# A change to a kernel

A Trainium2 kernel in Tile. Each change is traced through the code before it is run; then its result is given, and at the end why.

## The inputs

From the reference program:

~~~python
D_MODEL = 1024
BATCH = 1
SEQ = 1024
DEPTH = 2
GRID_W = 64
CHUNK = 128
Q_BLOCK = 128
D_A = D_MODEL // 2
H_A = 8
HD_A = D_A // H_A
D_B = D_MODEL // 2
HEAD_DIM = 64
H_B = D_B // HEAD_DIM
KV_HEADS = 2
Q_PER_KV = H_B // KV_HEADS
D_KV = KV_HEADS * HEAD_DIM
ROPE_AXIS_DIM = HEAD_DIM // 2
ROPE_THETA = 10000.0
EPS = 1e-6
SPLITS = (D_A, D_A, D_A, D_B, D_KV, D_KV, D_B)
D_IN = sum(SPLITS)
D_MIX = D_A + D_B
DEPTH_2 = 1
N_MIXERS = 4
NORM_EPS = 1e-6
GLA_HEADS = 4
GLA_DK = D_MODEL // 2
GLA_DV = D_MODEL
GLA_RANK = 16
GLA_TAU = 16.0
GLA_CHUNK = 64
GLA_IN = 2 * GLA_DK + 2 * GLA_DV + GLA_RANK
RWKV_HEAD = 64
RWKV_HEADS = D_MODEL // RWKV_HEAD
RWKV_DECAY_RANK = 64
RWKV_A_RANK = 64
RWKV_GATE_RANK = 128
RWKV_GN_EPS = 64e-5
RWKV_SHIFT_MIXES = 6
SB_HEADS = 16
SB_HEAD_DIM = D_MODEL // SB_HEADS
SB_BLOCK = 128
ML_HEADS = 4
ML_DK = D_MODEL // 2
ML_DV = D_MODEL
ML_CHUNK = 64
ML_IN = 2 * ML_DK + 2 * ML_DV + 2 * ML_HEADS
FFN_DIM = 2816
CONV_WIDTH = 3
def setup_inputs(seed=0):
    out = dict(first_inputs(seed))
    for name, value in second_inputs(seed + 1).items():
        if name != "x":
            out[name + "_2"] = value
    return out
def setup_inputs(seed=0):
    import zlib
    import numpy as np
    out = dict(_drawn_inputs(seed))
    spreads = {}
    factors = {'ln_a_b': 2.915,
     'q_norm_g': 8.0,
     'k_norm_g': 8.0,
     'l0_norm1_2': 3.939,
     'l0_gla_b_alpha_2': 3.648,
     'l0_gla_out_norm_2': 8.0,
     'l0_norm2_2': 6.1,
     'l0_ffn_conv_b_2': 6.28,
     'final_norm_2': 2.891}
    for name, (base, spread) in spreads.items():
        noise = np.random.default_rng([zlib.crc32(name.encode()), seed]).standard_normal(out[name].shape)
        drawn = base * np.exp(spread * noise) if base else spread * noise
        out[name] = jnp.asarray(drawn.astype(out[name].dtype))
    for name, factor in factors.items():
        out[name] = (out[name] * factor).astype(out[name].dtype)
    return out
~~~

## The kernel

This version passes the check below. Parts that the changes do not touch are left out, as marked.

~~~python
from contextlib import ExitStack
import numpy as np
import concourse.bass as bass
import concourse.tile as tile
from concourse import mybir
F32 = mybir.dt.float32
F32R = mybir.dt.float32r
U32 = mybir.dt.uint32
AF = mybir.ActivationFunctionType
ALU = mybir.AluOpType
AX = mybir.AxisListType
PSUM = bass.MemoryType.PSUM
DRAM = bass.MemoryType.DRAM
EPS = 1e-6
NT = 8
KT = 8
FT = 22
N_WARM = 20
def build(tc, a):
    nc = tc.nc
    seq = [0]
    def T(pool, shape, tag, dt=F32, bufs=None):
        seq[0] += 1
        return pool.tile(shape, dt, tag=tag, name=f"{tag}_{seq[0]}", bufs=bufs)
    def opened(stack, name, side="left"):
        return stack.enter_context(tc.tile_pool(name=name, bufs=1, side=side, reuse_waits="tile"))
    def opened_psum(stack, name):
        return stack.enter_context(tc.tile_pool(name=name, bufs=1, space=PSUM, reuse_waits="tile"))
    def tt(out, in0, in1, op, eng=None):
        (eng or nc.vector).tensor_tensor(out=out, in0=in0, in1=in1, op=op)
    def stt(out, in0, scalar, in1, op0, op1):
        nc.vector.scalar_tensor_tensor(out=out, in0=in0, scalar=scalar, in1=in1, op0=op0, op1=op1)
    def mm(out, lhsT, rhs, start, stop):
        nc.tensor.matmul(out, lhsT, rhs, start=start, stop=stop)
    def act(out, in_, func, **kw):
        nc.scalar.activation(out=out, in_=in_, func=func, **kw)
    def load(out, in_):
        nc.sync.dma_start(out=out, in_=in_)
    def split(hi, lo, src, on_act=False):
        if on_act:
            nc.scalar.copy(hi, src)
        else:
            nc.vector.tensor_copy(hi, src)
        tt(lo, src, hi, ALU.subtract)
    top = ExitStack()
    top.enter_context(tc.manual_schedule(engines={mybir.EngineType.PE}))
    cst = opened(top, "cst")
    dram = top.enter_context(tc.tile_pool(name="dram", bufs=1, space=DRAM))
    ident = T(cst, [128, 128], "ident")
    load(ident, a["cst"][:, 0:128])
    identr = T(cst, [128, 128], "identr", F32R)
    nc.vector.tensor_copy(identr, ident)
    nhalf = T(cst, [128, 8], "nhalf")
    nc.vector.memset(nhalf, -0.5)
    def rstd_of(ss, n=1):
        v = T(cst, [128, n], f"ve{n}", bufs=4)
        nc.vector.tensor_scalar(out=v, in0=ss, scalar1=EPS, scalar2=None, op0=ALU.add)
        r = T(cst, [128, n], f"rs{n}", bufs=4)
        tt(r, v, nhalf[:, 0:n], ALU.pow, nc.gpsimd)
        return r
    def bcast(p, src, n, tag, bufs=1):
        t = T(p, [128, n], tag, bufs=bufs)
        load(t, src.broadcast_to([128, n]))
        return t
    xpool = opened(top, "xpool")
    def big(dt=F32R):
        return T(xpool, [128, 8192], "X", dt, bufs=2)
    def hT_half():
        return big().rearrange("p (s k t) -> p s k t", s=2, k=KT)
    class Weights:
        def __init__(self, names, p, p5, n5):
            self.p, self.p5, self.n5 = p, p5, n5
            self.chunks = [a[m][i] for m in names for i in range(a[m].shape[0])]
            self.done = []
            self.at = 0
        def get(self, n=1, ahead=4, on_act=False):
            i, self.at = self.at, self.at + n
            self.fill(ahead, on_act)
            return self.done[i:i + n]
        def fill(self, ahead, on_act=False):
            while len(self.done) < min(self.at + ahead, len(self.chunks)):
                i = len(self.done)
                raw = T(self.p, [128, 1024], "raw", bufs=2)
                load(raw, self.chunks[i])
                if i < self.n5 and (i - self.n5) % 8 > 2:
                    w = T(self.p5, [128, 2, 1024], "w5", F32R, bufs=5)
                else:
                    w = T(self.p, [128, 2, 1024], "w", F32R, bufs=3)
                split(w[:, 0], w[:, 1], raw, on_act)
                self.done.append(w)
    def to_T(src, dst, c0, ps_pool, n, k0=0):
        for j in range(0, n, 4):
            ps = T(ps_pool, [128, 4, 128], "tr", bufs=2)
            for k in range(4):
                nc.tensor.transpose(ps[:, k], src[:, (j + k) * 128:(j + k + 1) * 128], ident)
            split(dst[:, 0, k0 + j:k0 + j + 4, c0:c0 + 128],
                  dst[:, 1, k0 + j:k0 + j + 4, c0:c0 + 128], ps, on_act=True)
    def norm_scale(xt, xn, g):
        ss = T(cst, [128, 1], "ss", bufs=4)
        act(xn, xt, AF.Square, scale=1.0 / 32, accum_out=ss)
        r = rstd_of(ss)
        stt(xn, xt, r, g, ALU.mult, ALU.mult)
    def steps3(ps, L, R, ks, first, last):
        for k in ks:
            mm(ps, L(k, 0), R(k, 0), k == first, False)
            mm(ps, L(k, 0), R(k, 1), False, False)
            mm(ps, L(k, 1), R(k, 0), False, k == last)
    def mm3(ps, L, R, n):
        steps3(ps, L, R, range(n), 0, n - 1)
    def stat(hT, t):
        h, c = hT[t // 4], (t % 4) * 128
        return lambda k, s: h[:, s, k, c:c + 128]
    def wcols(ws, ncol):
        per = 1024 // ncol
        v = [w.rearrange("p s (k c) -> p s k c", c=ncol) for w in ws]
        return lambda k, s: v[k // per][:, s, k % per, :]
    def tok(src, t):
        return src[t * 128:(t + 1) * 128, :]
    class Norms:
        def __init__(self, src, g, tile, ps_pool, ahead=2):
            self.src, self.g, self.tile, self.ps, self.ahead = src, g, tile, ps_pool, ahead
            self.raw, self.ready, self.at, self.hT = [], [], 0, None
        def fetch(self):
            xt = self.tile("xt")
            load(xt, tok(self.src, len(self.raw)))
            self.raw.append(xt)
        def start(self):
            t = len(self.ready)
            if t < NT:
                if t == len(self.raw):
                    self.fetch()
                xn = self.tile("xn")
                norm_scale(self.raw[t], xn, self.g)
                self.ready.append(xn)
        def next(self):
            if self.at == NT:
                return
            if self.hT is None:
                self.hT = [hT_half(), hT_half()]
            while len(self.ready) < min(NT, self.at + self.ahead):
                self.start()
            t, self.at = self.at, self.at + 1
            to_T(self.ready[t], self.hT[t // 4], (t % 4) * 128, self.ps, KT)
            self.start()
    x_cur = a["x"]
    sW = ExitStack()
    pW = opened(top, "pW")
    W = Weights(["w_in0", "w_out0", "w_in1", "w_out1", "gla_w_in", "gla_w_out", "w_up", "w_down"],
                pW, opened(sW, "pW5"), 94)
    g_pre = T(cst, [128, 1024], "gpre")
    for l in range(2):
        sP = ExitStack()
        psL = opened_psum(sP, f"psA{l}")
        def tr(dt=F32):
            return T(psL, [128, 4, 128], "tr", dt, bufs=2)
        x_new = T(dram, [1024, 1024], f"x{l}")
        q_d = T(dram, [1024, 512], f"q{l}")
        y_d = T(dram, [1024, 512], f"y{l}")
        gb_d = T(dram, [512, 1024], f"gb{l}")
        sE = ExitStack()
        pE = opened(sE, f"pE{l}", "right")
        vn = [T(pE, [128, NT, 512], f"vn{s}", F32R) for s in range(2)]
        sN = ExitStack()
        pN = opened(sN, f"pN{l}", "right")
        norms = Norms(x_cur, g_pre, lambda tag: T(pN, [128, 1024], tag, bufs=2), psL)
        if l == 0:
            norms.fetch()
            load(g_pre, a["pre_g"][0:1, :].broadcast_to([128, 1024]))
            warm = tr()
            for _ in range(N_WARM):
                mm(warm[:, 0], ident, ident, True, True)
            norms.start()
            ws = W.get(4, 0, True)
            norms.start()
        else:
            ws = W.get(4)
        norms.next()
        hT = norms.hT
        lng = bcast(pE, a["ln_a_g"][l:l + 1, :], 512, "lng")
        lnb = bcast(pE, a["ln_a_b"][l:l + 1, :], 512, "lnb")
        sb = T(pE, [128, 8], "sb")
        load(sb, a["sb"][l])
        def token_block(ws, ncol, use, after=None, mid=None):
            for t in range(NT):
                ps = T(psL, [128, 512], "mm", bufs=6)[:, 0:ncol]
                for ks in (range(0, 4), range(4, KT)):
                    steps3(ps, stat(hT, t), wcols(ws, ncol), ks, 0, KT - 1)
                    if mid is not None and ks[0] == 0:
                        mid(t)
                use(t, ps)
                if after is not None:
                    after(t)
        def use_v(t, ps):
            st = T(pE, [128, 6], "bn", bufs=2)
            nc.vector.bn_stats(out=st, in_=ps)
            mv = T(pE, [128, 2], "mv", bufs=2)
            nc.vector.bn_aggr(out=mv, in_=st)
            r = rstd_of(mv[:, 1:2])
            v1 = T(pE, [128, 512], "t1", bufs=4)
            stt(v1, ps, mv[:, 0:1], lng, ALU.subtract, ALU.mult)
            stt(v1, v1, r, lnb, ALU.mult, ALU.add)
            split(vn[0][:, t], vn[1][:, t], v1, on_act=True)
        token_block(ws, 512, use_v, lambda t: norms.next(), lambda t: t == 0 and norms.next())
        sN.close()
        sY = ExitStack()
        pY = opened(sY, f"pY{l}", "right")
        yA = T(pY, [128, NT, 512], "yA")
        wsT = W.get()[0]
        def spatial(h):
            ps = T(psL, [128, 512], "mm", bufs=6)
            mm3(ps, lambda k, s: wsT[:, s, h * 128:h * 128 + 128],
                lambda k, s: vn[s][:, :, h * 64:h * 64 + 64], 1)
            act(yA[:, :, h * 64:h * 64 + 64], ps.rearrange("p (c d) -> p c d", d=64),
                AF.Identity, bias=sb[:, h:h + 1])
        late = []
        def use_g(t, ps):
            th = T(pE, [128, 512], "t1", bufs=4)
            act(th, ps, AF.Tanh, scale=0.5)
            stt(th, th, 1.0, ps, ALU.add, ALU.mult)
            late.append((t, th))
            if t >= 1:
                while late:
                    i, x = late.pop(0)
                    stt(yA[:, i], x, 0.5, yA[:, i], ALU.mult, ALU.mult)
        def after_g(t):
            if t == 0:
                for h in range(8):
                    spatial(h)
        token_block(W.get(4), 512, use_g, after_g)
        def use_u(t, ps):
            tt(yA[:, t], ps, yA[:, t], ALU.mult)
            load(tok(y_d, t), yA[:, t])
        token_block(W.get(4), 512, use_u)
        sY.close()
        sE.close()
        sR = ExitStack()
        pR = opened(sR, f"pR{l}", "right")
        Kst = T(pR, [128, 2, 2, 1024], "K", F32R)
        V = T(pR, [128, NT, 2, 192], "V", F32R)
        sT_ = ExitStack()
        pT = opened(sT_, f"pT{l}", "right")
        cs = T(pT, [128, 2, NT, 64], "cs")
        load(cs, a["rope"])
        tab = T(pT, [128, 2, 2, NT, 64], "tab")
        for i, (nm, sc) in enumerate((("q_norm_g", 0.125), ("k_norm_g", 1.0))):
            g = bcast(pT, a[nm][l:l + 1, :], 64, "g64")
            gsw = T(pT, [128, 64], "gsw")
            gv, sv = (x.rearrange("p (b u i) -> p b u i", u=2, i=16) for x in (g, gsw))
            for u in range(2):
                nc.vector.tensor_copy(sv[:, :, u], gv[:, :, 1 - u])
            for j, x in enumerate((g, gsw)):
                stt(tab[:, i, j], cs[:, j], sc, x.unsqueeze(1).broadcast_to([128, NT, 64]), ALU.mult, ALU.mult)
        def rope(dst, ps, n, i, t):
            sq = T(pT, [128, n * 64], f"sq{n}", bufs=2)
            act(sq, ps, AF.Square, scale=0.125)
            hv = lambda x: x.rearrange("p (h d) -> p h d", d=64)
            s = T(pT, [128, n], f"s{n}", bufs=2)
            nc.vector.tensor_reduce(out=s, in_=hv(sq), axis=AX.X, op=ALU.add)
            r = rstd_of(s, n)
            qn = T(pT, [128, n * 64], f"qn{n}", bufs=2)
            tt(hv(qn), hv(ps), r.unsqueeze(2).broadcast_to([128, n, 64]), ALU.mult)
            tt(hv(dst), hv(qn), tab[:, i, 0, t].unsqueeze(1).broadcast_to([128, n, 64]), ALU.mult)
            w4 = lambda x: x.rearrange("p (h b u i) -> p h b u i", b=2, u=2, i=16)
            st4 = tab[:, i, 1, t].rearrange("p (b u i) -> p b u i", u=2, i=16)
            for u in range(2):
                tt(w4(sq)[:, :, :, u, :], w4(qn)[:, :, :, 1 - u, :],
                   st4[:, :, u, :].unsqueeze(1).broadcast_to([128, n, 2, 16]), ALU.mult, nc.gpsimd)
            tt(dst, dst, sq, ALU.add)
        def use_q(t, ps):
            qr = T(pT, [128, 512], "t1", bufs=2)
            rope(qr, ps, 8, 0, t)
            load(tok(q_d, t), qr)
        token_block(W.get(4), 512, use_q)
        kds = {}
        def use_kv(t, ps):
            vv = ps[:, 128:256].rearrange("p (v d) -> p v d", d=64)
            nc.scalar.copy(V[:, t, :, 0:64], vv)
            tt(V[:, t, :, 64:128], vv, V[:, t, :, 0:64], ALU.subtract)
            nc.scalar.copy(V[:, t, :, 128:192], V[:, t, :, 0:64])
            kr = T(pT, [128, 128], "kr", bufs=2)
            rope(kr, ps[:, 0:128], 2, 1, t)
            kd = kds[t] = T(pT, [128, 2, 2, 2, 64], "kd", F32R, bufs=3)
            kb = kr.rearrange("p (v d) -> p v d", d=64).unsqueeze(2).broadcast_to([128, 2, 2, 64])
            nc.vector.tensor_copy(kd[:, 0], kb)
            tt(kd[:, 1], kb, kd[:, 0], ALU.subtract)
        def turn_k(t):
            kd = kds.pop(t)
            pk = tr(F32R)
            for s in range(2):
                for v in range(2):
                    nc.tensor.transpose(pk[:, s * 2 + v], kd[:, s, v].rearrange("p e d -> p (e d)"), identr)
            nc.scalar.copy(Kst[:, :, :, t * 128:t * 128 + 128], pk.rearrange("p (s v) t -> p s v t", s=2))
        token_block(W.get(2), 256, use_kv, lambda t: turn_k(t - 2) if t >= 2 else None)
        ws = W.get(4)
        for hf in range(2):
            for j in range(4):
                ps = T(psL, [128, 512], "mm", bufs=6)
                mm3(ps, wcols(ws[j:j + 1], 128), lambda k, s: hT[hf][:, s, k, :], KT)
                th = T(pT, [128, 512], "t1", bufs=2)
                act(th, ps, AF.Tanh, scale=0.5)
                stt(th, th, 1.0, ps, ALU.add, ALU.mult)
                load(gb_d[j * 128:(j + 1) * 128, hf * 512:hf * 512 + 512], th)
                if kds:
                    turn_k(min(kds))
        sT_.close()
        sP.close()
        sB = ExitStack()
        psL = opened_psum(sB, f"psB{l}")
        pB = opened(sB, f"pB{l}", "right")
        pQ = opened(sB, f"pQ{l}", "right")
        g_post = bcast(cst, a["post_g"][l:l + 1, :], 1024, "gpost")
        g_pre = bcast(cst, a["pre_g"][1:2, :] if l == 0 else a["norm1"], 1024, "gpre")
        XB = big(F32).rearrange("p (u k) -> p u k", u=8)
        XA = big().rearrange("p (u s k h t) -> p u s k h t", u=8, s=2, k=2, h=2)
        qf, ya = XB[:, 7, 0:512], XB[:, 7, 512:1024]
        count = [0, 0]
        qss, qTs, Ps, gbs, pos, yTs = {}, {}, {}, {}, {}, {}
        def prep_load(qt):
            load(qf, tok(q_d, qt))
            gbs[qt] = T(pB, [128, 4, 128], "gb", bufs=2)
            load(gbs[qt], gb_d[:, qt * 128:qt * 128 + 128].rearrange("(j p) t -> p j t", p=128))
            qs = qss[qt] = T(pQ, [128, 8, 2, 64], "qs", F32R)
            split(qs[:, :, 0], qs[:, :, 1], qf.rearrange("p (h d) -> p h d", d=64))
        def prep_turn(g):
            qt, kv = divmod(g, 2)
            qT = qTs[g] = T(pQ, [128, 4, 128], "qT", F32R, bufs=2)
            pq = tr(F32R)
            for k in range(4):
                nc.tensor.transpose(pq[:, k], qss[qt][:, 4 * kv + k].rearrange("p s d -> p (s d)"), identr)
            nc.scalar.copy(qT, pq)
        def scores(g):
            qt, kv = divmod(g, 2)
            sm = T(pQ, [128, 4], "sm", bufs=3)
            P = {}
            for hh in (0, 2, 1, 3):
                ps = T(psL, [128, 1024], "S", bufs=2)
                for c in range(2):
                    for s in range(2):
                        mm(ps[:, 512 * c:512 * c + 512], qTs[g][:, hh],
                           Kst[:, s, kv, 512 * c:512 * c + 512], s == 0, s == 1)
                    if c == 0:
                        yield
                nm = T(pQ, [128, 1], "nm", bufs=4)
                nc.vector.reduce_max(out=nm, in_=ps, axis=AX.X, negate=True)
                P[hh] = XB[:, count[1] % 7]
                count[1] += 1
                act(P[hh], ps, AF.Exp, bias=nm, accum_out=sm[:, hh:hh + 1])
                if hh == 3:
                    ri = T(pQ, [128, 4], "ri", bufs=3)
                    nc.vector.reciprocal(ri, sm)
                    rb = T(pQ, [128, 4, 64], "rb")
                    nc.vector.tensor_copy(rb, ri.unsqueeze(2).broadcast_to([128, 4, 64]))
                    Ps[g] = P, rb
                yield
        def turn(g, u):
            qt, kv = divmod(g, 2)
            P, rb = Ps[g]
            pr, k2 = divmod(u, 4)
            ptr = tr().rearrange("p (k e) t -> p k e t", k=2)
            for k in range(2):
                for e in range(2):
                    kt = 2 * k2 + k
                    nc.tensor.transpose(ptr[:, k, e], P[pr + 2 * e][:, kt * 128:kt * 128 + 128], ident)
            PT = XA[:, count[0] % 8]
            count[0] += 1
            split(PT[:, 0], PT[:, 1], ptr, on_act=True)
            return PT
        def gate(g):
            qt, kv = divmod(g, 2)
            rb = Ps[g][1]
            pr_ = tr()[:, 0:2]
            for j in range(2):
                nc.tensor.transpose(pr_[:, j], rb[:, 2 * j:2 * j + 2].rearrange("p h d -> p (h d)"), ident)
            gr = gbs[qt][:, 2 * kv:2 * kv + 2]
            stt(gr, gr, 0.5, pr_, ALU.mult, ALU.mult)
        def attend(g, u, PT):
            qt, kv = divmod(g, 2)
            pr, k2 = divmod(u, 4)
            if k2 == 0:
                pos[pr] = T(psL, [128, 512], "po", bufs=1)[:, 0:256]
            po = pos[pr]
            for k in range(2):
                kt = 2 * k2 + k
                for s in range(2):
                    mm(po, V[:, kt, kv, pr * 64:pr * 64 + 128], PT[:, s, k].rearrange("p h t -> p (h t)"),
                       kt == 0 and s == 0, kt == 7 and s == 1)
            if k2 == 3:
                mine, other = slice(64 * pr, 64 * pr + 64), slice(64 - 64 * pr, 128 - 64 * pr)
                ol = T(pB, [128, 256], "ol")
                nc.scalar.copy(ol[mine], po[other])
                tt(ol[mine], po[mine], ol[mine], ALU.add)
                gr = gbs[qt][mine, 2 * kv:2 * kv + 2]
                tt(gr, ol[mine].rearrange("p (j t) -> p j t", j=2), gr, ALU.mult)
                if kv == 1 and pr == 1:
                    yb = yTs[qt, 1] = T(pB, [128, 2, 4, 128], "yb", F32R)
                    split(yb[:, 0], yb[:, 1], gbs.pop(qt), on_act=True)
        def turn_ya(qt):
            load(ya, tok(y_d, qt))
            yTs[qt, 0] = T(pB, [128, 2, 4, 128], "ya", F32R)
            to_T(ya, yTs[qt, 0], 0, psL, 4)
        def project(qt):
            xt = T(pB, [128, 1024], "xt")
            load(xt, tok(x_cur, qt))
            tmp = T(pB, [128, 1024], "tmp")
            ss = T(cst, [128, 2], "ss2", bufs=2)
            for c in range(2):
                ps = T(psL, [128, 512], "o", bufs=1)
                for k in range(KT):
                    steps3(ps, lambda k, s: yTs[qt, k // 4][:, s, k % 4, :], wcols(wo[4 * c:4 * c + 4], 512),
                           [k], 0, KT - 1)
                    if k < KT - 1:
                        yield
                sl = slice(512 * c, 512 * c + 512)
                act(tmp[:, sl], ps, AF.Square, scale=1.0 / 32, accum_out=ss[:, c:c + 1])
                tt(tmp[:, sl], ps, g_post[:, sl], ALU.mult)
                if c == 1:
                    s = T(cst, [128, 1], "ss", bufs=4)
                    tt(s, ss[:, 0:1], ss[:, 1:2], ALU.add)
                    r = rstd_of(s)
                    stt(xt, tmp, r, xt, ALU.mult, ALU.add)
                    load(tok(x_new, qt), xt)
                yield
        wo = W.get(8)
        prep_load(0)
        prep_turn(0)
        prep_turn(1)
        for _ in scores(0):
            pass
        lag, proj, queue = [], None, []
        for g in range(2 * NT):
            qt, kv = divmod(g, 2)
            nxt = scores(g + 1) if g + 1 < 2 * NT else iter(())
            if kv == 0 and qt + 1 < NT:
                prep_load(qt + 1)
            for u in range(8):
                PT = turn(g, u)
                next(nxt, None)
                if u == 1:
                    gate(g)
                if u == 5 and g + 2 < 2 * NT:
                    prep_turn(g + 2)
                if kv == 0 and u == 2 and qt > 0:
                    queue.append(project(qt - 1))
                if queue and next(queue[0], 0) == 0:
                    queue.pop(0)
                    if queue:
                        next(queue[0])
                if kv == 1 and u == 7:
                    turn_ya(qt)
                lag.append((g, u, PT))
                if len(lag) > 2:
                    attend(*lag.pop(0))
        queue.append(project(NT - 1))
        while lag:
            attend(*lag.pop(0))
        for p in queue:
            for _ in p:
                pass
        sB.close()
        sR.close()
        x_cur = x_new
    x_new = T(dram, [1024, 1024], "xg")
    y_d = T(dram, [1024, 1024], "yg")
    sH = ExitStack()
    pY = opened(sH, "pY", "right")
    yTs = {0: [T(pY, [128, 2, 4, 128], f"yT{j}", F32R) for j in range(2)]}
    sG = ExitStack()
    pG = opened(sG, "pG", "right")
    pG4 = opened(sG, "pG4", "right")
    psG = opened_psum(sG, "psG")
    aT = T(pG, [33, 1024], "aT")
    nc.vector.memset(aT[32:33], 1.0)
    wup = T(pG, [33, 512], "wup")
    load(wup, a["w_alpha_up"])
    tri = T(pG, [128, 128], "tri")
    load(tri, a["cst"][:, 128:256])
    mask = T(pG, [128, 128], "mask")
    load(mask, a["cst"][:, 256:384])
    was = T(pG, [128, 1536], "kk", F32R)[:, 0:1024].rearrange("p (k c) -> p k c", k=8)
    def f4(dt=F32):
        return T(pG4, [128, NT, 128], "f4", dt, bufs=5)
    norms = Norms(x_cur, g_pre, lambda tag: f4().rearrange("p t i -> p (t i)"), psG)
    norms.start()
    norms.start()
    on = bcast(cst, a["gla_out_norm"], 1024, "gpost")
    def gmm(n=512):
        return T(psG, [128, 512], "mm", bufs=2)[:, 0:n]
    def split_alpha():
        wal = f4()
        load(wal, a["w_alpha_down"])
        nc.vector.tensor_copy(was, wal)
        tt(was[:, :, 16:32], wal[:, :, 16:32], was[:, :, 0:16], ALU.subtract)
    def alpha_low():
        for hf in range(2):
            ps = gmm()
            for k in range(KT):
                for s in range(2):
                    mm(ps, was[:, k], hT[hf][:, s, k, :], k == 0 and s == 0, k == KT - 1 and s == 1)
            nc.scalar.copy(aT[0:32, hf * 512:hf * 512 + 512], ps[0:32])
    def log_decay(h):
        z = T(psG, [128, NT, 128], "big")
        for t in range(NT):
            mm(z[:, t], aT[:, t * 128:t * 128 + 128], wup[:, h * 128:h * 128 + 128], True, True)
        la = f4()
        act(la, z, AF.Abs)
        act(la, la, AF.Exp, scale=-1.0)
        act(la, la, AF.Ln, bias=1.0)
        stt(la, z, 0.0, la, ALU.min, ALU.subtract)
        return la
    ch = lambda x: x.rearrange("p t (c i) -> p t c i", c=2)
    def decays(la):
        bT = T(psG, [128, NT, 128], "big")
        for i in range(NT):
            mm(bT[:, i], la[:, i], tri, True, True)
        eb, enb, ek = f4(), f4(), f4()
        act(enb, bT, AF.Exp, scale=-1.0)
        bl = T(pG, [128, NT, 2, 1], "bl")
        nc.vector.tensor_copy(bl, ch(bT)[:, :, :, 63:64])
        tt(ch(ek), bl.broadcast_to([128, NT, 2, 64]), ch(bT), ALU.subtract)
        act(ek, ek, AF.Exp)
        act(eb, bT, AF.Exp)
        eA = T(pG, [128, NT, 1], "eA")
        eB = T(pG, [128, NT, 1], "eB")
        eAB = T(pG, [128, NT, 1], "eAB")
        nc.vector.tensor_copy(eA, eb[:, :, 63:64])
        nc.vector.tensor_copy(eB, eb[:, :, 127:128])
        tt(eAB, eA, eB, ALU.mult)
        return eb, enb, ek, eA, eB, eAB
    def chunks(h, v, rs, kT, sT, q128, eAB):
        S = None
        for t in range(NT):
# ... lines 532 to 538 left out
            if t < NT - 1:
# ... lines 540 to 544 left out
                S = Sn
            ss = T(cst, [128, 1], "ss", bufs=4)
            y = T(pG, [128, 256], "y", bufs=2)
            act(y, po, AF.Square, scale=1.0 / 16, accum_out=ss)
            r = rstd_of(ss)
            stt(y, po, r, on[:, h * 256:h * 256 + 256], ALU.mult, ALU.mult)
            stt(y, y, 0.5, rs[t], ALU.mult, ALU.mult)
            load(y_d[t * 128:t * 128 + 128, h * 256:h * 256 + 256], y)
            yield
    ws = W.get(2, 6)
    split_alpha()
    norms.next()
    norms.next()
    hT = norms.hT
    for h in range(4):
        if h:
            ws = W.get(2, 6)
            la = log_decay(h)
        v = []
        for t in range(NT):
            if h == 0 and t == 6:
                alpha_low()
                la = log_decay(0)
            ps = gmm(256)
            mm3(ps, stat(hT, t), wcols(ws, 256), KT)
            v.append(T(pG, [128, 256], "v", bufs=8))
            nc.scalar.copy(v[t], ps)
            if h == 0:
                norms.next()
            elif t == 3:
                dec = decays(la)
        if h == 0:
            dec = decays(la)
        eb, enb, ek, eA, eB, eAB = dec
        kk = T(pG, [128, 1536], "kk").rearrange("p (t c i) -> p t c i", t=NT, c=3)
        ke = f4()
        ws = W.get(1, 6)
        for hf in range(2):
            ps = gmm().rearrange("p (t i) -> p t i", t=4)
            mm3(ps.rearrange("p t i -> p (t i)"), wcols(ws, 128), lambda k, s: hT[hf][:, s, k, :], KT)
# ... lines 585 to 592 left out
        ws = W.get(1, 6)
        for hf in range(2):
# ... lines 595 to 608 left out
        ws = W.get(2, 6)
        for t in range(NT):
# ... lines 611 to 625 left out
            elif t > 1:
                next(run)
            if h == 3 and t == 4:
                y0 = f4().rearrange("p t i -> p (t i)")
                load(y0, tok(y_d, 0))
            elif h == 3 and t > 5:
                to_T(y0[:, 512 * (t - 6):], yTs[0][t - 6], 0, psG, 4)
    sG.close()
    pH = opened(sH, "pH", "right")
    psH = opened_psum(sH, "psH")
    g_pre = bcast(cst, a["norm2"], 1024, "gpre")
    hT = [hT_half(), hT_half()]
    wo = W.get(8, 0)
    def turn_y(t):
        y = yrs.pop(t)
        yTs[t] = [T(pH, [128, 2, 4, 128], f"yT{j}", F32R, bufs=2) for j in range(2)]
        for j in range(2):
            to_T(y[:, 512 * j:], yTs[t][j], 0, psH, 4)
            yield
    def turn_x(t):
        xn = T(pH, [128, 1024], "xn", bufs=3)
        norm_scale(xts.pop(t), xn, g_pre)
        for j in (0, 4):
            to_T(xn[:, 128 * j:], hT[t // 4], (t % 4) * 128, psH, 4, j)
            yield
# ... lines 651 to 658 left out
        xt = xts[t] = T(pH, [128, 1024], "xt", bufs=3)
# ... lines 660 to 672 left out
    xn = T(cst, [128, 1024], "gpost")
# ... lines 674 to 676 left out
    x_cur = x_new
# ... lines 678 to 687 left out
    cv = {}
    def up_mm(ps, w, hf):
        mm3(ps[:, 512 * hf:512 * hf + 512], w, lambda k, s: hT[hf][:, s, k, :], KT)
    def up_use(n, ps):
        i, g = divmod(n, 2)
        j = i + FT * g
        c = cv[g] = T(pU, [128, 1024], f"c{g}")
        act(c, ps, AF.Identity, scale=cw[:, j, 2:3], bias=cb[:, j:j + 1])
        stt(c[:, 1:], ps[:, :1023], cw[:, j, 1:2], c[:, 1:], ALU.mult, ALU.add)
        stt(c[:, 2:], ps[:, :1022], cw[:, j, 0:1], c[:, 2:], ALU.mult, ALU.add)
        if g == 1:
            th = T(pU, [128, 1024], "th")
            act(th, cv[0], AF.Tanh, scale=0.5)
            stt(th, th, 1.0, cv[0], ALU.add, ALU.mult)
            stt(gs[:, i], th, 0.5, cv[1], ALU.mult, ALU.mult)
    def gsplit(n):
        gT = gX[:, n % 4]
        split(gT[:, 0], gT[:, 1], gs[:, n % FT])
        return gT
    first = [(wcols(W.get(1, 2), 128), T(psU, [128, 1024], "u", bufs=3)) for _ in range(3)]
    for hf in range(2):
        for n, (w, ps) in enumerate(first):
            up_mm(ps, w, hf)
            if hf == 0 and n == 1:
                to_T(xn, hT[1], 384, psU, KT)
            if hf == 1:
                up_use(n, ps)
    for n in range(3, 2 * FT):
        w = wcols(W.get(1, 2), 128)
        ps = T(psU, [128, 1024], "u", bufs=3)
        up_mm(ps, w, 0)
        if n == 2 * FT - 1:
            gX = big().rearrange("p (u s k) -> p u s k", u=4, s=2)
            gTs = [gsplit(k) for k in range(2)]
        up_mm(ps, w, 1)
        up_use(n, ps)
    sU.close()
    sD = ExitStack()
    pD = opened(sD, "pD", "right")
    psD = opened_psum(sD, "psD")
    acc = big(F32).rearrange("p (t c) -> p t c", t=NT)
    load(acc, x_cur.rearrange("(t p) c -> p t c", p=128))
    gf = bcast(cst, a["final_norm"], 1024, "gpre")
    n = 0
    last = 4
    ssd = T(pD, [128, 2, NT], "ssd")
    def finish(t):
        ss = T(cst, [128, 1], "ss", bufs=4)
        tt(ss, ssd[:, 0, t:t + 1], ssd[:, 1, t:t + 1], ALU.add)
        r = rstd_of(ss)
        stt(acc[:, t], acc[:, t], r, gf, ALU.mult, ALU.mult)
        load(tok(a["out"], t), acc[:, t])
    for c in range(2):
        ps = [T(psD, [128, 512], "d", bufs=8) for t in range(NT)]
        gT, ww = {}, {}
        def down(t, ks):
            steps3(ps[t], lambda k, s: gT[k][:, s, t * 128:t * 128 + 128], lambda k, s: ww[k][:, s], ks, 0, FT - 1)
# ... lines 745 to 769 left out
def _rope_tables():
    inv = np.float32(10000.0) ** (-np.arange(0, 32, 2, dtype=np.float32) / np.float32(32))
    s = np.arange(1024)
    row, col = (s // 64).astype(np.float32), (s % 64).astype(np.float32)
    ar, ac = row[:, None] * inv[None, :], col[:, None] * inv[None, :]
    cos = np.concatenate([np.cos(ar), np.cos(ar), np.cos(ac), np.cos(ac)], 1)
    sin = np.concatenate([-np.sin(ar), np.sin(ar), -np.sin(ac), np.sin(ac)], 1)
    t = np.stack([cos, sin]).astype(np.float32).reshape(2, 8, 128, 64)
    return np.ascontiguousarray(t.transpose(2, 0, 1, 3))
def _constants():
    i = np.arange(128)
    same = (i[:, None] // 64) == (i[None, :] // 64)
    le = i[:, None] <= i[None, :]
    return np.concatenate([np.eye(128), (same & le) / 16.0, le], 1).astype(np.float32)
def _cols(w, n):
    k, c = w.shape[0] // 128, w.shape[1] // n
    per = 1024 // n
    return w.reshape(k // per, per, 128, c, n).transpose(3, 0, 2, 1, 4).reshape(c * (k // per), 128, 1024)
def pack(inputs):
    f = {k: np.asarray(v) for k, v in inputs.items()
         if not k.startswith(("l1_", "l2_", "l3_"))}
    d = {"x": f["x"][0], "cst": _constants(), "rope": _rope_tables()}
    for n in ("pre_g", "post_g", "ln_a_g", "ln_a_b", "q_norm_g", "k_norm_g"):
        d[n] = f[n]
    d["sb"] = f["spatial_b"].transpose(0, 2, 1)
    for l in range(2):
        w = f["w_in"][l]
        u, v, g, q, k, vv, gb = np.split(w, [512, 1024, 1536, 2048, 2176, 2304], axis=1)
        ws = f["spatial_w"][l].transpose(2, 0, 1).reshape(1, 128, 1024)
        d[f"w_in{l}"] = np.concatenate([_cols(v, 512), ws, _cols(g, 512), _cols(u, 512), _cols(q, 512),
                                        _cols(w[:, 2048:2304], 256), _cols(gb, 128)])
        d[f"w_out{l}"] = _cols(f["w_out"][l], 512)
    w = f["l0_gla_w_in_2"]
    parts = []
    for h in range(4):
        parts += [_cols(w[:, 1024 + 256 * h:1280 + 256 * h], 256), _cols(w[:, 512 + 128 * h:640 + 128 * h], 128),
                  _cols(w[:, 128 * h:128 * h + 128], 128), _cols(w[:, 2048 + 256 * h:2304 + 256 * h], 256)]
    d["gla_w_in"] = np.concatenate(parts)
    down = w[:, 3072:3088].reshape(8, 128, 16).transpose(1, 0, 2)
    d["w_alpha_down"] = np.concatenate([down, down, np.zeros((128, 8, 96), np.float32)], 2)
    up = f["l0_gla_w_alpha_up_2"]
    d["w_alpha_up"] = np.concatenate([up, up, f["l0_gla_b_alpha_2"][None]])
# ... lines 812 to 822 left out
def kernel(**inputs):
    import concourse.bacc as _bacc
    from concourse.bass_utils import run_bass_kernel_spmd as _run
    nc = _bacc.Bacc("TRN2", target_bir_lowering=False, num_devices=1)
    arrays = pack(inputs)
    aps = {k: nc.dram_tensor(k, v.shape, mybir.dt.from_np(v.dtype), kind="ExternalInput").ap()
           for k, v in arrays.items()}
    aps["out"] = nc.dram_tensor("out", (1024, 1024), F32, kind="ExternalOutput").ap()
    with tile.TileContext(nc) as tc:
        build(tc, aps)
    r = _run(nc, [arrays], core_ids=[0])
    return r.results[0]["out"][None]
~~~

## The check

Each version is built for the chip and then run in the instruction-level simulator with its race detector on. The run must end, and the outputs must be finite and agree with the reference within bounds. A version can fail by a data race, a semaphore race, a deadlock, NaN or inf, wrong values, a read of memory that it has not written, or a refusal by the build. The simulator fills memory that was never written with NaN and refuses most reads of bytes that still belong to an earlier tile. Tile gives a tile its slot at its first write; tiles of one tag take their slots in the order in which the code first writes them, while other ready work may be reordered; a deadlock over slots is found when the kernel is built.

## Change 1, to the kernel above

~~~diff
--- before.py
+++ after.py
@@ -63,10 +63,10 @@
         load(t, src.broadcast_to([128, n]))
         return t
     xpool = opened(top, "xpool")
-    def big(dt=F32R):
-        return T(xpool, [128, 8192], "X", dt, bufs=2)
-    def hT_half():
-        return big().rearrange("p (s k t) -> p s k t", s=2, k=KT)
+    def big(i, dt=F32R):
+        return T(xpool, [128, 8192], f"X{i}", dt)
+    def hT_half(i):
+        return big(i).rearrange("p (s k t) -> p s k t", s=2, k=KT)
     class Weights:
         def __init__(self, names, p, p5, n5):
             self.p, self.p5, self.n5 = p, p5, n5
@@ -95,9 +95,9 @@
                 nc.tensor.transpose(ps[:, k], src[:, (j + k) * 128:(j + k + 1) * 128], ident)
             split(dst[:, 0, k0 + j:k0 + j + 4, c0:c0 + 128],
                   dst[:, 1, k0 + j:k0 + j + 4, c0:c0 + 128], ps, on_act=True)
-    def norm_scale(xt, xn, g):
+    def norm_scale(xt, xn, g, junk=None):
         ss = T(cst, [128, 1], "ss", bufs=4)
-        act(xn, xt, AF.Square, scale=1.0 / 32, accum_out=ss)
+        act(xn if junk is None else junk, xt, AF.Square, scale=1.0 / 32, accum_out=ss)
         r = rstd_of(ss)
         stt(xn, xt, r, g, ALU.mult, ALU.mult)
     def steps3(ps, L, R, ks, first, last):
@@ -117,30 +117,34 @@
     def tok(src, t):
         return src[t * 128:(t + 1) * 128, :]
     class Norms:
-        def __init__(self, src, g, tile, ps_pool, ahead=2):
+        def __init__(self, src, g, tile=None, ps_pool=None, ahead=2):
             self.src, self.g, self.tile, self.ps, self.ahead = src, g, tile, ps_pool, ahead
-            self.raw, self.ready, self.at, self.hT = [], [], 0, None
-        def fetch(self):
-            xt = self.tile("xt")
+            self.raw, self.ready, self.at, self.hT = [], [], 0, []
+        def fetch(self, xt=None):
+            xt = self.tile("xt") if xt is None else xt
             load(xt, tok(self.src, len(self.raw)))
             self.raw.append(xt)
-        def start(self):
+        def start(self, xn=None, junk=None):
             t = len(self.ready)
             if t < NT:
                 if t == len(self.raw):
                     self.fetch()
-                xn = self.tile("xn")
-                norm_scale(self.raw[t], xn, self.g)
+                xn = self.tile("xn") if xn is None else xn
+                norm_scale(self.raw[t], xn, self.g, junk)
                 self.ready.append(xn)
+        def turn(self, j):
+            if self.at % 4 == 0 and j == 0:
+                self.hT.append(hT_half(self.at // 4))
+            t = self.at
+            to_T(self.ready[t][:, 512 * j:], self.hT[t // 4], (t % 4) * 128, self.ps, 4, 4 * j)
+            self.at += j
         def next(self):
             if self.at == NT:
                 return
-            if self.hT is None:
-                self.hT = [hT_half(), hT_half()]
             while len(self.ready) < min(NT, self.at + self.ahead):
                 self.start()
-            t, self.at = self.at, self.at + 1
-            to_T(self.ready[t], self.hT[t // 4], (t % 4) * 128, self.ps, KT)
+            self.turn(0)
+            self.turn(1)
             self.start()
     x_cur = a["x"]
     sW = ExitStack()
@@ -148,6 +152,7 @@
     W = Weights(["w_in0", "w_out0", "w_in1", "w_out1", "gla_w_in", "gla_w_out", "w_up", "w_down"],
                 pW, opened(sW, "pW5"), 94)
     g_pre = T(cst, [128, 1024], "gpre")
+    norms = Norms(x_cur, g_pre)
     for l in range(2):
         sP = ExitStack()
         psL = opened_psum(sP, f"psA{l}")
@@ -162,7 +167,7 @@
         vn = [T(pE, [128, NT, 512], f"vn{s}", F32R) for s in range(2)]
         sN = ExitStack()
         pN = opened(sN, f"pN{l}", "right")
-        norms = Norms(x_cur, g_pre, lambda tag: T(pN, [128, 1024], tag, bufs=2), psL)
+        norms.tile, norms.ps = lambda tag: T(pN, [128, 1024], tag, bufs=2), psL
         if l == 0:
             norms.fetch()
             load(g_pre, a["pre_g"][0:1, :].broadcast_to([128, 1024]))
@@ -172,9 +177,9 @@
             norms.start()
             ws = W.get(4, 0, True)
             norms.start()
+            norms.next()
         else:
             ws = W.get(4)
-        norms.next()
         hT = norms.hT
         lng = bcast(pE, a["ln_a_g"][l:l + 1, :], 512, "lng")
         lnb = bcast(pE, a["ln_a_b"][l:l + 1, :], 512, "lnb")
@@ -200,7 +205,7 @@
             stt(v1, ps, mv[:, 0:1], lng, ALU.subtract, ALU.mult)
             stt(v1, v1, r, lnb, ALU.mult, ALU.add)
             split(vn[0][:, t], vn[1][:, t], v1, on_act=True)
-        token_block(ws, 512, use_v, lambda t: norms.next(), lambda t: t == 0 and norms.next())
+        token_block(ws, 512, use_v, lambda t: t >= l and norms.next(), lambda t: l == t == 0 and norms.next())
         sN.close()
         sY = ExitStack()
         pY = opened(sY, f"pY{l}", "right")
@@ -218,12 +223,12 @@
             act(th, ps, AF.Tanh, scale=0.5)
             stt(th, th, 1.0, ps, ALU.add, ALU.mult)
             late.append((t, th))
-            if t >= 1:
+            if t >= 2:
                 while late:
                     i, x = late.pop(0)
                     stt(yA[:, i], x, 0.5, yA[:, i], ALU.mult, ALU.mult)
         def after_g(t):
-            if t == 0:
+            if t == 1:
                 for h in range(8):
                     spatial(h)
         token_block(W.get(4), 512, use_g, after_g)
@@ -234,15 +239,15 @@
         sY.close()
         sE.close()
         sR = ExitStack()
-        pR = opened(sR, f"pR{l}", "right")
+        pR = opened(sR, f"pR{l}")
         Kst = T(pR, [128, 2, 2, 1024], "K", F32R)
         V = T(pR, [128, NT, 2, 192], "V", F32R)
         sT_ = ExitStack()
         pT = opened(sT_, f"pT{l}", "right")
-        cs = T(pT, [128, 2, NT, 64], "cs")
+        cs = T(cst, [128, 1024], "gpost").rearrange("p (j t d) -> p j t d", j=2, t=NT)
         load(cs, a["rope"])
         tab = T(pT, [128, 2, 2, NT, 64], "tab")
-        for i, (nm, sc) in enumerate((("q_norm_g", 0.125), ("k_norm_g", 1.0))):
+        for i, nm, sc in ((1, "k_norm_g", 1.0), (0, "q_norm_g", 0.125)):
             g = bcast(pT, a[nm][l:l + 1, :], 64, "g64")
             gsw = T(pT, [128, 64], "gsw")
             gv, sv = (x.rearrange("p (b u i) -> p b u i", u=2, i=16) for x in (g, gsw))
@@ -251,7 +256,7 @@
             for j, x in enumerate((g, gsw)):
                 stt(tab[:, i, j], cs[:, j], sc, x.unsqueeze(1).broadcast_to([128, NT, 64]), ALU.mult, ALU.mult)
         def rope(dst, ps, n, i, t):
-            sq = T(pT, [128, n * 64], f"sq{n}", bufs=2)
+            sq = T(pT, [128, n * 64], f"sq{n}", bufs=n // 4 or 1)
             act(sq, ps, AF.Square, scale=0.125)
             hv = lambda x: x.rearrange("p (h d) -> p h d", d=64)
             s = T(pT, [128, n], f"s{n}", bufs=2)
@@ -266,42 +271,60 @@
                 tt(w4(sq)[:, :, :, u, :], w4(qn)[:, :, :, 1 - u, :],
                    st4[:, :, u, :].unsqueeze(1).broadcast_to([128, n, 2, 16]), ALU.mult, nc.gpsimd)
             tt(dst, dst, sq, ALU.add)
-        def use_q(t, ps):
-            qr = T(pT, [128, 512], "t1", bufs=2)
-            rope(qr, ps, 8, 0, t)
-            load(tok(q_d, t), qr)
-        token_block(W.get(4), 512, use_q)
         kds = {}
         def use_kv(t, ps):
             vv = ps[:, 128:256].rearrange("p (v d) -> p v d", d=64)
             nc.scalar.copy(V[:, t, :, 0:64], vv)
             tt(V[:, t, :, 64:128], vv, V[:, t, :, 0:64], ALU.subtract)
             nc.scalar.copy(V[:, t, :, 128:192], V[:, t, :, 0:64])
-            kr = T(pT, [128, 128], "kr", bufs=2)
+            kr = T(pT, [128, 128], "kr")
             rope(kr, ps[:, 0:128], 2, 1, t)
-            kd = kds[t] = T(pT, [128, 2, 2, 2, 64], "kd", F32R, bufs=3)
-            kb = kr.rearrange("p (v d) -> p v d", d=64).unsqueeze(2).broadcast_to([128, 2, 2, 64])
-            nc.vector.tensor_copy(kd[:, 0], kb)
-            tt(kd[:, 1], kb, kd[:, 0], ALU.subtract)
+            kd = kds[t] = T(pT, [128, 2, 128], "kd", F32R, bufs=3)
+            split(kd[:, 0], kd[:, 1], kr)
         def turn_k(t):
             kd = kds.pop(t)
-            pk = tr(F32R)
+            pk = tr(F32R)[:, 0:2]
             for s in range(2):
-                for v in range(2):
-                    nc.tensor.transpose(pk[:, s * 2 + v], kd[:, s, v].rearrange("p e d -> p (e d)"), identr)
-            nc.scalar.copy(Kst[:, :, :, t * 128:t * 128 + 128], pk.rearrange("p (s v) t -> p s v t", s=2))
+                nc.tensor.transpose(pk[:, s], kd[:, s], identr)
+            for v in range(2):
+                for e in range(2):
+                    nc.scalar.copy(Kst[64 * e:64 * e + 64, :, v, t * 128:t * 128 + 128], pk[64 * v:64 * v + 64])
         token_block(W.get(2), 256, use_kv, lambda t: turn_k(t - 2) if t >= 2 else None)
+        qTs, qss = {}, {}
+        def use_q(t, ps):
+            qr = T(pT, [128, 512], "t1", bufs=2)
+            rope(qr, ps, 8, 0, t)
+            if t == 0:
+                qss[0] = T(pT, [128, 8, 2, 64], "qs", F32R)
+                split_q(0, qr)
+            else:
+                load(tok(q_d, t), qr)
+        def split_q(qt, q):
+            split(qss[qt][:, :, 0], qss[qt][:, :, 1], q.rearrange("p (h d) -> p h d", d=64))
+        def prep_turn(g):
+            qt, kv = divmod(g, 2)
+            qT = qTs[g] = T(pR, [128, 4, 128], "qT", F32R, bufs=2)
+            pq = tr(F32R)
+            for k in range(4):
+                nc.tensor.transpose(pq[:, k], qss[qt][:, 4 * kv + k].rearrange("p s d -> p (s d)"), identr)
+            nc.scalar.copy(qT, pq)
+        token_block(W.get(4), 512, use_q, lambda t: kds and turn_k(min(kds)))
         ws = W.get(4)
-        for hf in range(2):
-            for j in range(4):
-                ps = T(psL, [128, 512], "mm", bufs=6)
-                mm3(ps, wcols(ws[j:j + 1], 128), lambda k, s: hT[hf][:, s, k, :], KT)
-                th = T(pT, [128, 512], "t1", bufs=2)
-                act(th, ps, AF.Tanh, scale=0.5)
-                stt(th, th, 1.0, ps, ALU.add, ALU.mult)
-                load(gb_d[j * 128:(j + 1) * 128, hf * 512:hf * 512 + 512], th)
-                if kds:
-                    turn_k(min(kds))
+        def gate_b(u, ps, th):
+            hf, j = 1 - u // 4, u % 4
+            for k in range(0, KT, 2):
+                steps3(ps, wcols(ws[j:j + 1], 128), lambda k, s: hT[hf][:, s, k, :], range(k, k + 2), 0, KT - 1)
+                if k < KT - 2:
+                    yield
+            act(th, ps, AF.Tanh, scale=0.5)
+            stt(th, th, 1.0, ps, ALU.add, ALU.mult)
+            load(gb_d[j * 128:(j + 1) * 128, hf * 512:hf * 512 + 512], th)
+            yield
+        for u in range(6):
+            for _ in gate_b(u, T(psL, [128, 512], "mm", bufs=6), T(pT, [128, 512], "t1", bufs=2)):
+                pass
+            if u in (1, 2):
+                prep_turn(u - 1)
         sT_.close()
         sP.close()
         sB = ExitStack()
@@ -310,24 +333,19 @@
         pQ = opened(sB, f"pQ{l}", "right")
         g_post = bcast(cst, a["post_g"][l:l + 1, :], 1024, "gpost")
         g_pre = bcast(cst, a["pre_g"][1:2, :] if l == 0 else a["norm1"], 1024, "gpre")
-        XB = big(F32).rearrange("p (u k) -> p u k", u=8)
-        XA = big().rearrange("p (u s k h t) -> p u s k h t", u=8, s=2, k=2, h=2)
+        XB = big(1, F32).rearrange("p (u k) -> p u k", u=8)
         qf, ya = XB[:, 7, 0:512], XB[:, 7, 512:1024]
         count = [0, 0]
-        qss, qTs, Ps, gbs, pos, yTs = {}, {}, {}, {}, {}, {}
+        Ps, gbs, pos, yTs = {}, {}, {}, {}
         def prep_load(qt):
-            load(qf, tok(q_d, qt))
             gbs[qt] = T(pB, [128, 4, 128], "gb", bufs=2)
-            load(gbs[qt], gb_d[:, qt * 128:qt * 128 + 128].rearrange("(j p) t -> p j t", p=128))
-            qs = qss[qt] = T(pQ, [128, 8, 2, 64], "qs", F32R)
-            split(qs[:, :, 0], qs[:, :, 1], qf.rearrange("p (h d) -> p h d", d=64))
-        def prep_turn(g):
-            qt, kv = divmod(g, 2)
-            qT = qTs[g] = T(pQ, [128, 4, 128], "qT", F32R, bufs=2)
-            pq = tr(F32R)
-            for k in range(4):
-                nc.tensor.transpose(pq[:, k], qss[qt][:, 4 * kv + k].rearrange("p s d -> p (s d)"), identr)
-            nc.scalar.copy(qT, pq)
+            for j in (0, 2):
+                load(gbs[qt][:, j:j + 2], gb_d[128 * j:128 * j + 256, qt * 128:qt * 128 + 128]
+                     .rearrange("(j p) t -> p j t", p=128))
+            if qt:
+                load(qf, tok(q_d, qt))
+                qss[qt] = T(pQ, [128, 8, 2, 64], "qs", F32R)
+                split_q(qt, qf)
         def scores(g):
             qt, kv = divmod(g, 2)
             sm = T(pQ, [128, 4], "sm", bufs=3)
@@ -420,18 +438,22 @@
                     stt(xt, tmp, r, xt, ALU.mult, ALU.add)
                     load(tok(x_new, qt), xt)
                 yield
-        wo = W.get(8)
+        wo = W.get(8, 0)
+        units = [gate_b(6, T(psL, [128, 512], "o", bufs=1), T(pB, [128, 1024], "xt")[:, 0:512]),
+                 gate_b(7, T(psL, [128, 512], "po", bufs=1), T(pB, [128, 1024], "tmp")[:, 0:512])]
+        for i, _ in enumerate(scores(0)):
+            next(units[i // 4])
+        XA = big(0).rearrange("p (u s k h t) -> p u s k h t", u=8, s=2, k=2, h=2)
         prep_load(0)
-        prep_turn(0)
-        prep_turn(1)
-        for _ in scores(0):
-            pass
-        lag, proj, queue = [], None, []
+        norms = Norms(x_new, g_pre, ps_pool=psL)
+        lag, queue = [], []
         for g in range(2 * NT):
             qt, kv = divmod(g, 2)
             nxt = scores(g + 1) if g + 1 < 2 * NT else iter(())
             if kv == 0 and qt + 1 < NT:
                 prep_load(qt + 1)
+            if g == 2 * NT - 1:
+                W.fill(4, True)
             for u in range(8):
                 PT = turn(g, u)
                 next(nxt, None)
@@ -450,12 +472,18 @@
                 lag.append((g, u, PT))
                 if len(lag) > 2:
                     attend(*lag.pop(0))
+                if g == 2 * NT - 1 and u in (1, 3, 5):
+                    i = u // 2 + 1
+                    norms.fetch(XB[:, i])
+                    norms.start(XB[:, i], XB[:, 3 if i < 3 else 4])
         queue.append(project(NT - 1))
         while lag:
             attend(*lag.pop(0))
         for p in queue:
-            for _ in p:
-                pass
+            for i in range(16):
+                if p is queue[-1] and i % 2 == 0 and i < 12:
+                    norms.turn(i // 2 % 2)
+                next(p, None)
         sB.close()
         sR.close()
         x_cur = x_new
@@ -479,9 +507,7 @@
     was = T(pG, [128, 1536], "kk", F32R)[:, 0:1024].rearrange("p (k c) -> p k c", k=8)
     def f4(dt=F32):
         return T(pG4, [128, NT, 128], "f4", dt, bufs=5)
-    norms = Norms(x_cur, g_pre, lambda tag: f4().rearrange("p t i -> p (t i)"), psG)
-    norms.start()
-    norms.start()
+    norms.tile, norms.ps = lambda tag: f4().rearrange("p t i -> p (t i)"), psG
     on = bcast(cst, a["gla_out_norm"], 1024, "gpost")
     def gmm(n=512):
         return T(psG, [128, 512], "mm", bufs=2)[:, 0:n]
@@ -553,8 +579,6 @@
             yield
     ws = W.get(2, 6)
     split_alpha()
-    norms.next()
-    norms.next()
     hT = norms.hT
     for h in range(4):
         if h:
@@ -569,9 +593,9 @@
             mm3(ps, stat(hT, t), wcols(ws, 256), KT)
             v.append(T(pG, [128, 256], "v", bufs=8))
             nc.scalar.copy(v[t], ps)
-            if h == 0:
+            if h == 0 and t:
                 norms.next()
-            elif t == 3:
+            elif h and t == 3:
                 dec = decays(la)
         if h == 0:
             dec = decays(la)
@@ -634,7 +658,7 @@
     pH = opened(sH, "pH", "right")
     psH = opened_psum(sH, "psH")
     g_pre = bcast(cst, a["norm2"], 1024, "gpre")
-    hT = [hT_half(), hT_half()]
+    hT = [hT_half(0), hT_half(1)]
     wo = W.get(8, 0)
     def turn_y(t):
         y = yrs.pop(t)
@@ -717,7 +741,7 @@
         ps = T(psU, [128, 1024], "u", bufs=3)
         up_mm(ps, w, 0)
         if n == 2 * FT - 1:
-            gX = big().rearrange("p (u s k) -> p u s k", u=4, s=2)
+            gX = big(0).rearrange("p (u s k) -> p u s k", u=4, s=2)
             gTs = [gsplit(k) for k in range(2)]
         up_mm(ps, w, 1)
         up_use(n, ps)
@@ -725,7 +749,7 @@
     sD = ExitStack()
     pD = opened(sD, "pD", "right")
     psD = opened_psum(sD, "psD")
-    acc = big(F32).rearrange("p (t c) -> p t c", t=NT)
+    acc = big(1, F32).rearrange("p (t c) -> p t c", t=NT)
     load(acc, x_cur.rearrange("(t p) c -> p t c", p=128))
     gf = bcast(cst, a["final_norm"], 1024, "gpre")
     n = 0
@@ -796,8 +820,8 @@
         w = f["w_in"][l]
         u, v, g, q, k, vv, gb = np.split(w, [512, 1024, 1536, 2048, 2176, 2304], axis=1)
         ws = f["spatial_w"][l].transpose(2, 0, 1).reshape(1, 128, 1024)
-        d[f"w_in{l}"] = np.concatenate([_cols(v, 512), ws, _cols(g, 512), _cols(u, 512), _cols(q, 512),
-                                        _cols(w[:, 2048:2304], 256), _cols(gb, 128)])
+        d[f"w_in{l}"] = np.concatenate([_cols(v, 512), ws, _cols(g, 512), _cols(u, 512),
+                                        _cols(w[:, 2048:2304], 256), _cols(q, 512), _cols(gb, 128)])
         d[f"w_out{l}"] = _cols(f["w_out"][l], 512)
     w = f["l0_gla_w_in_2"]
     parts = []
~~~

### Trace

1. The hunks, in order.
- `big(i)`/`hT_half(i)`: one tag "X" with two slots becomes tags X0 and X1, one slot each.
- `norm_scale` gains `junk`.
- `Norms`: optional destinations, a half-token `turn(j)`, and `hT` grown as a list.
- `norms` is built before the loop. Layer 1 inherits tokens that are already turned.
- `use_g`: the spatial step moves from t=0 to t=1, the late multiply to t>=2.
- `pR` goes to the left side. `cs` goes into the cst tag "gpost". The rope tables are built k first, and sq2 gets one buffer.
- kv comes before q, with a smaller `kd` and a different `turn_k`. q tile 0 is split on chip, and `qT` sits in pR.
- `gate_b` is a generator; units 6 and 7 move into phase B on tags "o" and "po".
- `prep_load` uses two gb loads. `W.fill(4, True)` comes at g=15.
- Norms for the next stage run in XB. The drain loop takes 16 trips per projection.
- GLA drops its two starts and two nexts. Explicit indices go to the later `big` calls. `pack` swaps q and kv.

2. X1 lifetime. Does XB overwrite hT[1] while gate matmuls still read it? `hf = 1 - u // 4` gives hf=1 for u=0..3 and hf=0 for u=4..7. Units 0..3 precede XB in PE program order, and PE is manually scheduled. `XA = big(0)` is created after the loop over `scores(0)`, which runs units 6 and 7, the last readers of hT[0]. Both handovers follow their last readers.

3. Generator counts. `scores` yields twice per head, 8 in all, so `units[i // 4]` gets four `next` calls each. `gate_b` yields at k=0, 2, 4 and after its store: four. Both units therefore finish, `load(gb_d...)` included, before `prep_load(0)` reads columns 0..127 of all 512 rows. PSUM in psB: tr 2, S 4, po 1, o 1 = 8 banks. The units take the first "o" and "po" tiles, and `project` and `attend` take later ones.

4. Weight slots. Layer 0 chunks: v 0-3, ws 4, g 5-8, u 9-12, kv 13-14, q 15-18, gb 19-22, wo 23-30. `pack` now concatenates kv before q, matching `W.get(2)` then `W.get(4)`. Three "w" and five "w5" slots make chunk i reuse the slot of i-8, so wo 29 and 30 wait for chunks 21 and 22, read by units 6 and 7. Is that a cycle, since `wo = W.get(8, 0)` is written in the code before those reads? The units need no wo chunk, and blocked splits on DVE leave other ready work free. PE reaches the units before any `project`. No cycle. At g=15 `W.fill(4, True)` asks for 31..34, which wait for wo[0..3]; `project(7)` frees those without needing 31..34.

5. kv. `kd` is [128, 2, 128], filled by `split(kd[:, 0], kd[:, 1], kr)`. `turn_k` transposes two blocks into `pk[:, 0:2]`, whose partitions are v*64+d. The four ACT copies put `pk[64 * v:64 * v + 64]`, [64, 2, 128], into `Kst[64 * e:..., :, v, ...]` of the same shape. Each v thus lands on both halves, the old (e d) layout. The operands start at partitions 0 or 64, and the Trainium skill lets ScalarE read PSUM. After the kv block tokens 6 and 7 remain; the q block turns them at t=0 and t=1. At most three `kd` tiles live at once against bufs=3.

6. q tile 0. Who writes `qss[0]` before `prep_turn(0)`? `use_q(0)` allocates it in pT and calls `split_q(0, qr)`, defined before the block runs. `prep_turn(0)` and `(1)` run at u=1 and 2, before `sT_.close()`. Row block 0 of `q_d` is never written; `if qt:` keeps it from being read.

7. Space during pT, in bytes per partition. Left: X 65536, raw 8192, w 24576, w5 40960, cst about 10208 = 149472. pR: K 16384, V 12288, qT 4096 = 32768. pT: tab 8192, g64+gsw 512, sq8 4096, sq2 512, s8+s2 128, qn8 4096, qn2 1024, t1 4096, kr 512, kd 3072, qs 4096 = 30336. Total 212576 against about 208 KiB. The earlier version: 149472 + 28672 + 34432 (cs 4096, kd 6144, kr and sq2 1024 each, no qs) = 212576 too. The new peak equals the old one, so a small error in cst shifts both alike. Phase B needs 32768 + 21504 + 5440, well below.

8. `cs` in "gpost": its readers are the four table `stt` calls, and `g_post` is loaded into the same slot after them; Tile holds that first write until the readers release it. At layer 1 `cs` waits for `project`'s reads of the old `g_post`.

9. XB at g=15. P buffers go by count 4g mod 7: g=14 holds 0,1,2,3; g=15 has counts 60..63 = 4,5,6,0 for heads 0,2,1,3. At u=1, 3, 5 the fetches write XB 1, 2, 3, whose last readers were the transposes of g=14. Junk is XB 3, then XB 4 at u=5. Does anything still need XB 4? Head 0 is transposed only at u=0..3 (`pr`=0); u=4..7 read XB 6 and 0. Free. `norm_scale` then scales in place, with the square sent to junk. Rows 0..383 of `x_new` were stored by projects 0..2 long before, and `g_pre` already holds the next stage's gain.

10. Drain. `project` has 16 yields, and its last work precedes the 16th, so `range(16)` completes a fresh one. `project(6)` is already part way and is finished first. For `project(7)`, i=0,2,..,10 call `turn` with 0,1,0,1,0,1: three tokens. The first call makes `hT_half(0)` on X0; XA's last readers are attends already emitted. `to_T(src[:, 512*j:], ..., 4, 4*j)` writes blocks 4j..4j+3, and "tr" exists in psB.

11. Layer 1 starts with at=3 and ready=3. After t=1 token 3 is turned, after t=2 token 4 (appending X1, with XB's readers past), after t=5 token 7. Tile t always precedes its `stat`. GLA: nexts at t=1..5 turn 3..7, and `alpha_low` at t=6 finds all eight. f4 rotates one wal, then xt/xn pairs, each released by an earlier token's `to_T`.

12. `use_g`: th 0, 1, 2 are held, within t1 bufs=4. Spatial writes yA after t=1, and the multiply comes at t=2. The last trip, t=7, empties `late`.

13. End: `gX = big(0)` comes after the last `up_mm(ps, w, 0)`, hT[0]'s last reader; `acc = big(1)` follows hT[1]'s readers. The left-out lines (651-687, 745-769) hold no printed edit; they are not judged.

14. Weighing. No fault followed from the printed lines. The riskiest new access is the norm tiles written into XB 1..4 during g=15, closed by the 4, 5, 6, 0 placement of the last P buffers and `P[pr + 2 * e]`. Next is the SBUF peak, which equals the old one. The forecast is that the version passes.

Verdict before the run: it passes the check (chance of passing: 85 in 100).

### Result

The version passed the check.

## Why change 1 passed

A near version produced NaN or inf:

~~~text
NonfiniteError: gb0_8_84 has 32768 nan elements, 100%
~~~

From that version to this one (the hunks that bear on the fault; 12 others are left out):

~~~diff
--- before.py
+++ after.py
@@ -441,9 +440,10 @@
                 yield
         wo = W.get(8, 0)
-        prep_load(0)
         units = [gate_b(6, T(psL, [128, 512], "o", bufs=1), T(pB, [128, 1024], "xt")[:, 0:512]),
                  gate_b(7, T(psL, [128, 512], "po", bufs=1), T(pB, [128, 1024], "tmp")[:, 0:512])]
         for i, _ in enumerate(scores(0)):
             next(units[i // 4])
+        XA = big(0).rearrange("p (u s k h t) -> p u s k h t", u=8, s=2, k=2, h=2)
+        prep_load(0)
         norms = Norms(x_new, g_pre, ps_pool=psL)
         lag, queue = [], []
~~~

The easiest place to break is the DRAM tile `gb_d`. The change moves gate units 6 and 7 into phase B. With `hf, j = 1 - u // 4, u % 4` they have hf=0 and j=2, 3, so they store rows 256..511, columns 0..511. `prep_load(0)` reads columns 0..127 of all 512 rows, half of them from those units.

What keeps it right is code order. `prep_load(0)` stands after the loop `next(units[i // 4])`. `scores(0)` yields 8 times, and each unit needs 4 calls, the last ending in `load(gb_d[...], th)`. Both stores are therefore traced before the read, and Tile, which orders accesses as traced, makes the read wait.

The near version called `prep_load(0)` before the units existed. Its second load, j=2, took 256 rows by 128 columns of bytes nobody had written: 256 × 128 = 32768 elements, all NaN, the count and the 100% in the message. The name `gb0_8` fits layer 0's `gb_d`, the eighth tile created. The message does not quote the line, but `prep_load` is the only printed reader of `gb_d`, and name, count and 100% all fit its j=2 load. That unwritten memory is NaN is the simulator's rule; the missing order is in the code. The near version on a chip: not run.

The trace in hindsight. The forecast was right. One clause is false: step 11 has each `f4` slot released by an earlier token's `to_T`, but that holds for the `xn` tiles only; `wal` is released by the reads in `split_alpha`, and each `xt` by the last `stt` of `norm_scale`. The rotation holds all the same. Step 3 decided it: it counted eight `scores` yields and four per unit, and placed both `load(gb_d...)` stores before `prep_load(0)`. Step 14 instead ranked the norm tiles in XB as the riskiest access; that place holds by its 4, 5, 6, 0 count, but the near version broke at the one closed in step 3. The space sum in step 7 recounts to 212576 bytes, and the result settles that it fits. Step 4's claim that blocked splits leave other work free leaned on scheduler behaviour; the passing build settles that no slot cycle exists. Step 13 set aside left-out lines, which the pass covers in the simulator only.

To carry over. When producers of a DRAM scratch tile are moved later and turned into generators, work out which rows the delayed units write, and check that enough `next` calls run their stores before the first read in code order.
